# A change to a kernel

A Trainium2 kernel in Tile. Each change is traced through the code before it is run; then its result is given, and at the end why.

## The inputs

From the reference program:

~~~python
D_MODEL = 1024
BATCH = 1
SEQ = 512
DEPTH = 1
GRID_W = 64
CTX_LEN = 256
NORM_EPS = 1e-6
ROPE_BASE = 10000.0
MASK_VALUE = -1e30
DA_HEADS = 4
DA_HEAD_DIM = 64
Q_BLOCK = 128
WA_HEADS = 8
WA_KV_HEADS = 2
WA_GROUP = WA_HEADS // WA_KV_HEADS
WA_HEAD_DIM = 64
WINDOW = 128
BAND_BLOCK = WINDOW
QA_COLS = DA_HEADS * 2 * DA_HEAD_DIM
KA_COLS = DA_HEADS * 2 * DA_HEAD_DIM
VA_COLS = DA_HEADS * 2 * DA_HEAD_DIM
QB_COLS = WA_HEADS * WA_HEAD_DIM
KB_COLS = WA_KV_HEADS * WA_HEAD_DIM
VB_COLS = WA_KV_HEADS * WA_HEAD_DIM
IN_COLS = QA_COLS + KA_COLS + VA_COLS + QB_COLS + KB_COLS + VB_COLS
SPLIT_POINTS = [QA_COLS, QA_COLS + KA_COLS, QA_COLS + KA_COLS + VA_COLS,
                QA_COLS + KA_COLS + VA_COLS + QB_COLS,
                QA_COLS + KA_COLS + VA_COLS + QB_COLS + KB_COLS]
DA_OUT = DA_HEADS * 2 * DA_HEAD_DIM
WA_OUT = WA_HEADS * WA_HEAD_DIM
MIX_WIDTH = DA_OUT + WA_OUT
N_EXPERTS = 32
TOP_K = 4
D_EXPERT = 1024
SWIGLU_LIMIT = 7.0
def setup_inputs(seed: int = 0) -> dict:
    key = jax.random.key(seed)
    ks = jax.random.split(key, 24)
    D, L, E, F = D_MODEL, DEPTH, N_EXPERTS, D_EXPERT
    nrm = lambda k, s: jax.random.normal(k, s, jnp.float32)
    return {
        "x": nrm(ks[0], (BATCH, SEQ, D)),
        "c": nrm(ks[1], (BATCH, D)),
        "ctx": nrm(ks[2], (BATCH, CTX_LEN, D)),
        "c_ctx": nrm(ks[3], (D,)),
        "w_mod": nrm(ks[4], (L, D, 6 * D)) * (0.5 * D ** -0.5),
        "b_mod": nrm(ks[5], (L, 6 * D)) * 0.02,
        "norm1_g": 1.0 + 0.05 * nrm(ks[6], (L, D)),
        "w_in": nrm(ks[7], (L, D, IN_COLS)) * D ** -0.5,
        "lam_q1": 0.1 * nrm(ks[8], (L, DA_HEAD_DIM)),
        "lam_k1": 0.1 * nrm(ks[9], (L, DA_HEAD_DIM)),
        "lam_q2": 0.1 * nrm(ks[10], (L, DA_HEAD_DIM)),
        "lam_k2": 0.1 * nrm(ks[11], (L, DA_HEAD_DIM)),
        "subln_g": 1.0 + 0.05 * nrm(ks[12], (L, 2 * DA_HEAD_DIM)),
        "sink": 0.5 * nrm(ks[13], (L, WA_HEADS)),
        "w_out": nrm(ks[14], (L, MIX_WIDTH, D)) * MIX_WIDTH ** -0.5,
        "norm2_g": 1.0 + 0.05 * nrm(ks[15], (L, D)),
        "w_router": nrm(ks[16], (L, D, E)) * D ** -0.5,
        "b_router": 0.01 * nrm(ks[17], (L, E)),
        "w_gate_up": nrm(ks[18], (L, E, D, 2 * F)) * D ** -0.5,
        "b_gate_up": 0.01 * nrm(ks[19], (L, E, 2 * F)),
        "w_down": nrm(ks[20], (L, E, F, D)) * F ** -0.5,
        "b_down": 0.01 * nrm(ks[21], (L, E, D)),
        "final_g": 1.0 + 0.05 * nrm(ks[22], (D,)),
    }
def setup_inputs(seed=0):
    import zlib
    import numpy as np
    out = dict(_drawn_inputs(seed))
    spreads = {}
    factors = {'norm1_g': 4.751,
     'lam_q1': 3.79,
     'lam_k1': 26.336,
     'lam_q2': 64.0,
     'subln_g': 4.238,
     'sink': 8.0,
     'b_router': 19.688,
     'b_gate_up': 42.533,
     'b_down': 52.503,
     'lam_k2': 3.713,
     'norm2_g': 2.863}
    for name, (base, spread) in spreads.items():
        noise = np.random.default_rng([zlib.crc32(name.encode()), seed]).standard_normal(out[name].shape)
        drawn = base * np.exp(spread * noise) if base else spread * noise
        out[name] = __import__('jax').numpy.asarray(drawn.astype(out[name].dtype))
    for name, factor in factors.items():
        out[name] = (out[name] * factor).astype(out[name].dtype)
    return out
~~~

## The kernel

This version passes the check below. Parts that the changes do not touch are left out, as marked.

~~~python
import math
from contextlib import ExitStack
import numpy as np
import concourse.bass as bass
import concourse.tile as tile
from concourse import mybir
from concourse._compat import with_exitstack
F32 = mybir.dt.float32
F32R = mybir.dt.float32r
BF16 = mybir.dt.bfloat16
I32 = mybir.dt.int32
U32 = mybir.dt.uint32
AF = mybir.ActivationFunctionType
OP = mybir.AluOpType
AX = mybir.AxisListType
PSUM = bass.MemoryType.PSUM
DRAM = bass.MemoryType.DRAM
D = 1024
# ... lines 19 to 21 left out
KB = 8
E = 32
# ... lines 24 to 28 left out
KN = {'ek': 4, 'pinF': 'G', 'pinG': '', 'st2': (2,), 'pinE': '', 'pinA': 'V', 'gA': ((2, 0), (0, 0)), 'esq': 'h0 l0 h1 l1 h2 l2 h3 a1 h4 h5 a1 l4 h6 a1 a1 t l3 y h7 l5 u l6 l7', 'gE': {2: 384}, 'eord': ((4, 0), (4, 1), (5, 0), (5, 1), (6, 0), (7, 0), (6, 1), (7, 1)), 'eo': (0, 1, 2, 3), 'pm': 0, 'rs0': 1, 'rq0': 6, 'ns': 5, 'stg': 0, 'so': '01tpmsqcv', 'pin0': 'S', 'gu0': (9, 12, 15), 'k2': 2, 'k2e': 'GV', 'pin2': 'V', 'bgS': 'S', 'a2': 0, 'aq': 0, 'sp0': 14, 'hTV': 1, 'c1': 3, 'c2': 4, 'c3': 4, 'es': 0, 'pin': 'PSG', 'hi1': 0, 'lo1': 'V', 'lo2': 'VG', 'a3': 'V', 'mA': 'G', 'mB': 'G', 'mC': 'VG', 'p2': 'G', 'n2': 5, 'mseq': (0, 2, 1, 3), 'mj': 4, 'np': 0, 'ys': (0, 2), 'f0': ((), (0, 1), (2, 3), (4, 5)), 'yh': 3, 'snk': 'VS', 'rx': 1, 'sx': 2, 'spl': 4, 'lastV': 1, 'gk': 0, 'g0': 2, 'pc': ('ABG', 'ABG'), 'm1': 1, 'tG': 9, 'own': 1, 'hold': '', 'qcut': (slice(0, 6), slice(6, 8)), 'g1': 1, 'nV': 0, 'op8': range(0, 8), 'st': 0, 'p1': 'G', 'qj': 9, 'ord': 'c0x1s', 'sA': 1, 'sB': 1, 'scB': 'VS'}
PUMP_A, MOD_RATE = (4.5, 7.5, 3, 0.9, 0.9), 0.65
@with_exitstack
def tile_block(ctx: ExitStack, tc: tile.TileContext, a: dict, out: bass.AP, dbg=None):
    nc = tc.nc
    pinned = [""]
# ... lines 35 to 45 left out
    PE, V, S, G = [Engine(getattr(nc, n), c) for n, c in (("tensor", "P"), ("vector", "V"), ("scalar", "S"), ("gpsimd", "G"))]
# ... lines 47 to 49 left out
        if dbg is not None and name in dbg:
            nc.sync.dma_start(dbg[name], ap)
    def gp2(out, x, y, op):
        G.tensor_tensor(out, x, y, op=op)
    def split(hi, lo, src, eng=None):
        S.copy(hi, src)
        (eng or V).tensor_tensor(lo, src, hi.bitcast(F32), op=OP.subtract)
    def mm3(ps, sh, sl, mh, ml, first, last):
        PE.matmul(ps, sh, mh, start=first, stop=False)
        PE.matmul(ps, sh, ml, start=False, stop=False)
        PE.matmul(ps, sl, mh, start=False, stop=last)
# ... lines 61 to 63 left out
    const = ctx.enter_context(tc.tile_pool(name="const", bufs=1))
    dr = ctx.enter_context(tc.tile_pool(name="dr", bufs=1, space=DRAM))
    xT_es, ps_es, early = ExitStack(), ExitStack(), ExitStack()
    wP = ctx.enter_context(tc.tile_pool(name="wP", bufs=1))
# ... lines 68 to 71 left out
    ps = ps_es.enter_context(tc.tile_pool(name="psF", bufs=1, space=PSUM))
    psR = psR_es.enter_context(tc.tile_pool(name="psR", bufs=1, space=PSUM, side="right"))
    ep = early.enter_context(tc.tile_pool(name="early", bufs=1, side="right"))
    def pair(pool, shape, name, bufs=None):
        return (pool.tile(shape, F32R, name=name + "h", bufs=bufs),
                pool.tile(shape, F32R, name=name + "l", bufs=bufs))
    def ps_tp():
        return ps.tile([128, 4, 128], F32, name="tp", bufs=2)
    def ps_pj():
        return ps.tile([128, 512], F32, name="pj", bufs=2)
# ... lines 82 to 84 left out
        return wP.tile([128, 2048], F32, name="w8", bufs=3)
    def wsplit(w, eng=None):
        p = wP.tile([128, 2, 1024], F32R, name="wp", bufs=5)
# ... lines 88 to 111 left out
        mod_w[mod_seq[j // 2], j % 2] = load_mod(mod_seq[j // 2], j % 2, w8() if j < 3 else wP.tile([128, 2048], F32, name="wp", bufs=5))
# ... lines 113 to 124 left out
    ident = const.tile([128, 128], F32, name="ident")
    ones = const.tile([128, 128], F32, name="ones")
    G.memset(ones, 1.0)
    G.affine_select(out=ident, in_=ones, pattern=[[1, 128]], compare_op=OP.is_equal, fill=0.0,
                    base=0, channel_multiplier=-1)
# ... lines 130 to 154 left out
        S.activation(sq, xr[t], AF.Square, accum_out=ss)
        rstd_of(rs, ss, D)
        V.tensor_scalar_mul(xr[t], xr[t], rs)
    def x_turn(t):
        for hf in range(2):
            tp = ps_tp()
# ... lines 161 to 224 left out
        for kb in kbs:
# ... lines 226 to 261 left out
    tiles = []
# ... lines 263 to 268 left out
    def product_T(p, n, got):
        wh, wl = [v.rearrange("p (kb f) -> p kb f", kb=8) for v in p]
# ... lines 271 to 284 left out
        V.stream_shuffle(out=sw, in_=pj, mask=swap)
# ... lines 286 to 313 left out
    def project_k(p, kh, kl):
        got, first = [], True
        for cost in product_T(p, TA, got):
            if got and first:
                first = False
# ... lines 319 to 321 left out
    def project_V(hs, va):
        for t in range(6):
            pj = ps_pj()
            tk = slice(t * 128, (t + 1) * 128)
            for kb in range(KB):
                wh, wl = hs[kb // 4]
# ... lines 328 to 353 left out
    def job_bv(p):
# ... lines 355 to 360 left out
        for t in range(0, 6, 2):
            tp = ps_tp()
# ... lines 363 to 412 left out
    def add(tag, t, parts, gen):
# ... lines 414 to 438 left out
    def prep(j, eng=G):
        if j < len(jobs) and j not in split_w:
            tag, t, parts, gen = jobs[j]
            fetch(t)
            if 2 <= j < KN["n2"] and KN["p2"] == "V":
                eng = V
            split_w[j] = [wsplit(w, eng) for w in parts(loaded[t])] if parts else loaded[t]
    def run_jobs():
        for j, (tag, t, parts, gen) in enumerate(jobs):
# ... lines 448 to 451 left out
            first = True
            for cost in gen(split_w[j]):
                if first:
                    first = False
# ... lines 456 to 461 left out
    done, held, runner = set(), set(), run_jobs()
# ... lines 463 to 488 left out
        elif what in "01":
# ... lines 490 to 492 left out
    pinned[0] = KN["pin0"]
# ... lines 494 to 535 left out
    pinned[0] = ""
# ... lines 537 to 556 left out
    def scores_A(h, hf, c):
# ... lines 558 to 570 left out
        for i in ((0, 1) if KN["sA"] else ()):
            V.tensor_reduce(nm[:, i:i + 1], sv[:, i], axis=AX.X, op=OP.max, negate=True)
        if not KN["sA"]:
            V.tensor_reduce(nm, sv, axis=AX.X, op=OP.max, negate=True)
        pp = []
        for i in range(2):
            p = ap.tile([128, TA], F32, name=f"p{c}", bufs=2)
            S.activation(p, s[:, i * TA:(i + 1) * TA], AF.Exp, bias=nm[:, i:i + 1], accum_out=l[:, i:i + 1])
            pp.append(p)
        return pp, l
    eps2 = {}
    def difference(h, hf, c0, c1):
        (p0, l0), (p1, l1) = c0, c1
# ... lines 584 to 587 left out
        V.scalar_tensor_tensor(l1, l1, neglam, l0, op0=OP.mult, op1=OP.mult)
        for i in range(2):
            V.scalar_tensor_tensor(p0[i], p1[i], l1[:, i:i + 1], p0[i], op0=OP.mult, op1=OP.add)
        return p0
    def turn_A(aa, jj):
        tp = ps_tp()
        for j in range(2):
            for q in range(2):
                PE.transpose(tp[:, 2 * j + q, :], aa[q][:, (2 * jj + j) * 128:(2 * jj + j + 1) * 128], ident)
        at = pair(ap, [128, 2, 256], "aT", 2)
        split(*[v.rearrange("p a b -> p (a b)") for v in at], tp.rearrange("p a b -> p (a b)"))
        return at
    def mix_A(h, hf, jj, at, o):
        vs = slice((h % 2) * 128, (h % 2) * 128 + 128)
        for j in range(2):
            v = vs_[h // 2][2 * jj + j]
            mm3(o[:, hf * 256:hf * 256 + 256], v[:, 0, vs], v[:, 1, vs], at[0][:, j], at[1][:, j],
                jj + j == 0, jj + j == 3)
    def subln(h, o):
# ... lines 607 to 609 left out
        S.activation(y1, o, AF.Copy, scale=g08)
        rr = ap.tile([128, 4], F32, name="rr", bufs=2)
        def sums():
            sp = ps_tp()
            for qb in range(4):
                PE.matmul(sp[:, 0, qb:qb + 1], sqo[:, qb * 128:(qb + 1) * 128], ones[:, 0:1], start=True, stop=True)
            ms = ap.tile([128, 4], F32, name="ms", bufs=2)
            V.scalar_tensor_tensor(ms, sp[:, 0, 0:4], 1.0 / 128, eps2[h], op0=OP.mult, op1=OP.add)
            G.tensor_tensor(rr, ms, mhalf, op=OP.pow)
        def scale():
            rb = ps_tp()
            for qb in range(4):
                PE.transpose(rb[:, qb, :], rr[:, qb:qb + 1].to_broadcast([128, 128]), ident)
            V.tensor_mul(y1, y1, rb.rearrange("p a b -> p (a b)"))
            dma(YA_d[h], y1)
        return [sums, scale]
    later = []
    def units_A(h, hf):
# ... lines 628 to 632 left out
        c1 = scores_A(h, hf, 1)
# ... lines 634 to 637 left out
        c0 = scores_A(h, hf, 0)
        aa = difference(h, hf, c0, c1)
# ... lines 640 to 643 left out
        at = [turn_A(aa, 0), turn_A(aa, 1)]
        pump(PUMP_A[2])
        mix_A(h, hf, 0, at[0], oA[h])
        at.append(turn_A(aa, 2))
        pump(PUMP_A[3])
        mix_A(h, hf, 1, at[1], oA[h])
        pump(PUMP_A[4])
        mix_A(h, hf, 2, at[2], oA[h])
        if hf:
            later.extend(subln(h, oA[h]))
    oA = {}
    for h in range(4):
        for hf in range(2):
            if (h, hf) == (0, 0):
                held.add("v1")
# ... lines 659 to 663 left out
            if (h, hf) == (2, 1) and KN["hold"]:
                held.add(KN["hold"])
# ... lines 666 to 668 left out
    if KN["hold"]:
        next(last_A)
    held.clear()
    finish(f"bq{3}")
    xT_es.close()
    b_es = ExitStack()
    bp = b_es.enter_context(tc.tile_pool(name="Bp", bufs=1))
# ... lines 676 to 683 left out
    V.tensor_copy(identb, ident)
    mprev = bp.tile([128, 128], BF16, name="mprev")
    mnext = bp.tile([128, 128], BF16, name="mnext")
    for m_, st, cm in ((mprev, 1, -1), (mnext, -1, 1)):
        V.memset(m_, 0.0)
        G.affine_select(out=m_, in_=m_, pattern=[[st, 128]], compare_op=OP.is_ge, fill=NEG, base=0,
# ... lines 690 to 699 left out
    def scores_B(n, m):
# ... lines 701 to 713 left out
        for i in range(2):
# ... lines 715 to 717 left out
            if n > 0:
                masks.append((mprev, C))
            if n < 3:
                masks.append((mnext, nk - 128))
            ksl = lambda x0, x1: slice(T + x0, T + x1) if x0 < C else slice(b0 * 128 + x0 - C, b0 * 128 + x1 - C)
            for x0, x1 in cuts:
                PE.matmul(s[:, x0:x1], q[:, hd], kB[:, g, ksl(x0, x1)], start=True, stop=False)
                mk = [(mt_, y) for mt_, y in masks if x0 <= y < x1]
                PE.matmul(s[:, x0:x1], q[rw, hd], kB[rw, 2, ksl(x0, x1)], start=False, stop=not mk)
                for j, (mt_, y) in enumerate(mk):
                    PE.matmul(s[:, y:y + 128], identb, mt_, start=False, stop=j == len(mk) - 1)
            if not own and KN["snk"] == "P":
                PE.matmul(s[:, nk:nk + 1], ones3, sink3[:, hd:hd + 1], start=True, stop=True)
# ... lines 731 to 733 left out
        for i in range(0 if own or KN["snk"] == "P" else 2):
            (V.tensor_copy if KN["snk"][i] == "V" else S.copy)(sv[i][:, nk:w], sinkB[:, 2 * m + i:2 * m + i + 1])
        for i in range(2):
            V.tensor_reduce(nm[:, i:i + 1], sv[i][:, 0:w], axis=AX.X, op=OP.max, negate=True)
        if own:
            es = bp.tile([128, 3, 2], F32, name="esB", bufs=1)
            V.tensor_scalar_mul(es[:, 0], sinkB[:, 2 * m:2 * m + 2], -1.0)
            V.tensor_tensor(nm, nm, es[:, 0], op=OP.min)
            V.tensor_add(es[:, 1], nm, sinkB[:, 2 * m:2 * m + 2])
            S.activation(es[:, 2], es[:, 1], AF.Exp)
        pp = []
        for i in range(2):
            p = bp.tile([128, 641], F32, name="pB", bufs=5)
            S.activation(p[:, 0:w], sv[i][:, 0:w], AF.Exp, bias=nm[:, i:i + 1], accum_out=rs[:, i:i + 1])
            pp.append(p)
        if own:
            V.tensor_add(rs, rs, es[:, 2])
        V.reciprocal(rs, rs)
        for i in range(2):
            if KN["scB"][i] == "S":
                S.activation(pp[i][:, 0:nk], pp[i][:, 0:nk], AF.Copy, scale=rs[:, i:i + 1])
# ... lines 755 to 758 left out
    def turn_B(pp, bl):
        w = len(bl) * 256
        tp = ps_tp().rearrange("p a b -> p (a b)")
        for i, x in enumerate(bl):
            for j in range(2):
                PE.transpose(tp[:, (2 * i + j) * 128:(2 * i + j + 1) * 128], pp[j][:, x * 128:(x + 1) * 128], ident)
        pt = pair(bp, [128, 512], "pT", 2)
        split(pt[0][:, 0:w], pt[1][:, 0:w], tp[:, 0:w])
        return pt
    def mix_B(m, pt, bl, blocks, o):
        half = slice((m % 2) * 256, (m % 2) * 256 + 256)
        for i, x in enumerate(bl):
            for r in range(2):
                PE.matmul(o[:, half], vB[:, blocks[x], m // 2, :], pt[r][:, i * 256:i * 256 + 256],
                          start=x == 0 and r == 0, stop=x == len(blocks) - 1 and r == 1)
    def put_B(g, o, y):
        ov = o.rearrange("p (j q) -> p j q", j=4)
        yb = bp.tile([128, 2, 128], F32, name="yB", bufs=1)
        S.copy(yb[0:64], ov[64:128, 0::2, :])
        S.copy(yb[64:128], ov[0:64, 1::2, :])
# ... lines 779 to 781 left out
        split(y[:, 0, fb], y[:, 1, fb], yb)
# ... lines 783 to 785 left out
    def prep_out(kb):
# ... lines 787 to 790 left out
        p = wP.tile([128, 2, 1024], F32R, name="wp" if kb < 5 else "w8", bufs=5 if kb < 5 else 3)
        wo_h[kb], wo_l[kb] = p[:, 0], p[:, 1]
        split(p[:, 0], p[:, 1], w, G if kb in KN["op8"] else V)
    Yt = {}
    def load_Y(n, hs=range(4)):
        if n not in Yt:
            Yt[n] = ((lp if n else bp).tile([128, 4, 128], F32, name="ya", bufs=1),
                     (big if n else bp).tile([128, 2, 8, 128], F32R, name="two"))
        for h in hs:
            dma(Yt[n][0][:, h], YA_d[h][:, n * 128:(n + 1) * 128])
    def start_Y(n, hs=slice(0, 4)):
        ya, y = Yt[n]
        tc.keep_in_program_order(nc.scalar.copy(y[:, 0, hs], ya[:, hs]))
        tc.keep_in_program_order(nc.vector.tensor_sub(y[:, 1, hs], ya[:, hs], y[:, 0, hs].bitcast(F32)))
    units = [(n, m) for n in range(4) for m in range(4)]
    load_Y(0, range(3))
    for kb in range(KN["np"]):
# ... lines 808 to 814 left out
    for kb in range(KN["np"], 2):
        prep_out(kb)
    A_es.close()
    mo = ctx.enter_context(tc.tile_pool(name="moeP", bufs=1, side="right"))
    big = ctx.enter_context(tc.tile_pool(name="big", bufs=5, side="right"))
    x1P = ctx.enter_context(tc.tile_pool(name="x1P", bufs=1, side="right"))
    lp_es = ExitStack()
    lp = lp_es.enter_context(tc.tile_pool(name="late", bufs=1, side="right"))
# ... lines 823 to 834 left out
    wr = lp.tile([128, 4, 2, E], F32, name="wr")
    dma(wr, a["w_router"][0].rearrange("(c p j) e -> p c j e", c=4, j=2))
    brB = lp.tile([128, E], F32, name="brB")
    dma(brB, a["b_router"].to_broadcast([128, E]))
# ... lines 839 to 844 left out
    def router_vectors():
        kp = tc.keep_in_program_order
        kp(V.scalar_tensor_tensor(G2B, G2B, 1.0, nb, op0=OP.add, op1=OP.mult))
        pb = ps_tp()[:, 0, 0:E]
        for kb in range(KB):
            kp(PE.matmul(pb, shc[:, kb // 2, kb % 2:kb % 2 + 1].to_broadcast([128, 128]), wr[:, kb // 2, kb % 2],
                         start=kb == 0, stop=kb == KB - 1))
        kp(V.tensor_add(brB, brB, pb))
        kp(S.copy(bdr, bd[0:96]))
        kp(V.tensor_sub(bdr[64:96], bd[64:96], bdr[64:96].bitcast(F32)))
    iotaE = lp.tile([128, E], F32, name="iotaE")
    G.iota(iotaE, pattern=[[1, E]], base=0, channel_multiplier=0, allow_small_or_imprecise_dtypes=True)
    onesb = lp.tile([128, 128], BF16, name="onesb")
    V.memset(onesb, 1.0)
    trib = lp.tile([128, 128], BF16, name="trib")
    G.affine_select(out=trib, in_=onesb, pattern=[[1, 128]], compare_op=OP.is_ge, fill=0.0, base=0,
# ... lines 861 to 863 left out
    Gt = lp.tile([128, E], F32, name="Gt")
    g3 = lp.tile([128, 3, E], F32R, name="g3")
    selb = lp.tile([128, 4, E], BF16, name="selb")
    pos = mo.tile([128, 4, E], F32, name="pos")
    iotaS = mo.tile([128, 128], F32, name="iotaS")
    G.iota(iotaS, pattern=[[1, 128]], base=1, channel_multiplier=0, allow_small_or_imprecise_dtypes=True)
    tokf = lp.tile([128, 4], F32, name="tokf")
    G.iota(tokf, pattern=[[128, 4]], base=0, channel_multiplier=1, allow_small_or_imprecise_dtypes=True)
    slot_d = [dr.tile([(T + 1) * E, 3], F32, name=f"slot{k}_d") for k in range(4)]
    fill = lp.tile([128, E * 3], F32, name="fill")
    V.memset(fill, 0.0)
    for k in range(4):
        dma(slot_d[k][E:].rearrange("(c p e) w -> p c (e w)", c=4, e=E), fill[:, None, :].to_broadcast([128, 4, 3 * E]))
    slot_t = mo.tile([128, E, 3], F32, name="slot_t")
    slot_i = mo.tile([128, E], I32, name="slot_i")
# ... lines 879 to 882 left out
    def slot_rows(tab, parts, idx):
        for q in parts:
            V.tensor_add(tab, tab, q)
        V.scalar_tensor_tensor(tab[:, :, 0], tab[:, :, 2], dumr[:, 1:2], tab[:, :, 0], op0=OP.mult, op1=OP.add)
        V.tensor_scalar(idx, tab[:, :, 0], dumr[:, 0:1], None, op0=OP.add)
# ... lines 888 to 892 left out
    py = {}
    def out_proj(n, kbs, fs_=range(2)):
        y = Yt[n][1]
        for kb in kbs:
            if kb == 0:
                py[n] = [ps_pj(), ps_pj()]
            for f in fs_:
                fs = slice(f * 512, (f + 1) * 512)
                mm3(py[n][f], y[:, 0, kb], y[:, 1, kb], wo_h[kb][:, fs], wo_l[kb][:, fs], kb == 0, kb == KB - 1)
# ... lines 902 to 917 left out
        S.activation(sq, x1[t], AF.Square, accum_out=ss)
        rstd_of(rs, ss, D)
        rt[t] = t1, rs, late
    def route_T(t):
        hx = rt[t][0].rearrange("s (c p j) -> s c j p", c=4, j=2)
        hT = []
        for hf in range(2):
            tp = ps_tp()
            for k in range(4):
                kb = hf * 4 + k
                PE.transpose(tp[:, k, :], hx[:, kb // 2, kb % 2, :], ident)
            hT.append(lp.tile([128, 4, 128], F32, name=("hT", "ya")[hf], bufs=1))
            S.copy(hT[hf], tp)
        rt[t] += hT, hx
    def route(t):
        t1, rs, late, hT, hx = rt[t]
        pl = ps_tp()[:, 0, 0:E]
        for kb in range(KB):
            PE.matmul(pl, hT[kb // 4][:, kb % 4], wr[:, kb // 2, kb % 2], start=kb == 0, stop=kb == KB - 1)
        choose(t, pl)
        V.scalar_tensor_tensor(t1, t1, rs, sh2B, op0=OP.mult, op1=OP.add)
        dma(hx_d[t * 128:(t + 1) * 128, :], t1)
        h2 = big.tile([128, 2, 8, 128], F32R, name="two")
        split(h2[:, 0].rearrange("s (c j) p -> s c j p", c=4), h2[:, 1].rearrange("s (c j) p -> s c j p", c=4), hx, late)
        hx2.append(h2)
    def choose(t, pl):
        rs = rt[t][1]
        lg = lp.tile([128, E], F32, name="lg", bufs=2)
        V.scalar_tensor_tensor(lg, pl, rs, brB, op0=OP.mult, op1=OP.add)
# ... lines 947 to 950 left out
        eq = lp.tile([128, 4, E], F32, name="eq", bufs=1)
        V.tensor_tensor(eq, iotaE[:, None, :].to_broadcast([128, 4, E]),
                        mi[:, 0:4, None].to_broadcast([128, 4, E]), op=OP.is_equal)
        V.tensor_reduce(selb[:, t], eq.rearrange("p k e -> p e k"), axis=AX.X, op=OP.max)
# ... lines 955 to 958 left out
        S.activation(ge, mx[:, 0:4], AF.Exp, bias=ng, accum_out=gs)
        rt[t] = [eq, mi, ge, gs]
    def positions(t):
        pr = ps_tp()[:, 0, 0:E]
        for u in range(t + 1):
            PE.matmul(pr, trib if u == t else onesb, selb[:, u], start=u == 0, stop=u == t)
        V.tensor_mul(pos[:, t], pr, selb[:, t])
        rt[t].append(pr)
    def enter_slots(t):
        eq, mi, ge, gs, pr = rt.pop(t)
        pk = lp.tile([128, 4, E], F32, name="pk")
        V.tensor_mul(pk, eq, pr[:, None, :].to_broadcast([128, 4, E]))
        rk = lp.tile([128, 4], F32, name="rk", bufs=2)
        V.tensor_reduce(rk, pk, axis=AX.X, op=OP.add)
        si = lp.tile([128, 4], I32, name="si", bufs=2)
        V.scalar_tensor_tensor(si, rk, float(E), mi[:, 0:4], op0=OP.mult, op1=OP.add)
        V.reciprocal(gs, gs)
        val = lp.tile([128, 4, 3], F32, name="val", bufs=2)
        V.memset(val[:, :, 2], 1.0)
        V.tensor_copy(val[:, :, 0], tokf[:, t:t + 1].to_broadcast([128, 4]))
        V.tensor_scalar_mul(val[:, :, 1], ge, gs)
        for k in range(4):
            nc.gpsimd.indirect_dma_start(out=slot_d[k], out_offset=bass.IndirectOffsetOnAxis(ap=si[:, k:k + 1], axis=0),
                                         in_=val[:, k, :], in_offset=None)
        V.tensor_mul(eq, eq, val[:, :, 1:2].to_broadcast([128, 4, E]))
        V.tensor_reduce(Gt, eq.rearrange("p k e -> p e k"), axis=AX.X, op=OP.add)
        V.tensor_copy(g3[:, 0], Gt)
        V.tensor_copy(g3[:, 2], Gt)
        V.tensor_sub(g3[:, 1], Gt, g3[:, 0].bitcast(F32))
    def rank(t):
# ... lines 989 to 997 stand in the diff
        t1 = lp.tile([128, D], F32, name="t1", bufs=2)
        for f in range(2):
            fs = slice(f * 512, (f + 1) * 512)
            pb = bank().rearrange("p a b -> p (a b)")
            PE.matmul(pb, GtT[t], bdr[:, fs], start=True, stop=True)
            V.tensor_mul(t1[:, fs], pb, g2B[:, fs])
        (eng or G).tensor_tensor(x1[t], x1[t], t1, op=OP.add)
        (dma2 if KN['aq'] else nc.gpsimd.dma_start)(acc[t * 128:(t + 1) * 128, :], x1[t])
    for i, (n, m) in enumerate(units):
        nxt = scores_B(*units[i + 1]) if i < 15 else None
        if m % 2 == 0:
            o = ps_o()
        pp, blocks = cur
        if m == 0 and n > 0:
            start_Y(n)
        if n == 0 and m == KN["ys"][0]:
            start_Y(n, slice(0, KN["yh"]))
        if n == 0 and m == KN["ys"][1]:
# ... lines 1016 to 1021 left out
        for k, bl in enumerate(bls):
            if k == 2:
                pts.append(turn_B(pp, bl))
# ... lines 1025 to 1035 left out
        if n > 1 and m == 0:
            turn_gates(n - 2)
            start_acc(n - 2, ps_tp)
# ... lines 1039 to 1047 left out
    most = mo.tile([1, 1], I32, name="most")
    dump("pos", pos)
    b_es.close()
    kv_es.close()
    spl = ctx.enter_context(tc.tile_pool(name="spl", bufs=KN["spl"]))
    gp = ctx.enter_context(tc.tile_pool(name="gp", bufs=1))
    bg = gp.tile([128, 2048], F32R, name="bg")
    selE = gp.tile([128, E], F32R, name="selE")
    s7 = dumr[:, 2:3]
    nchunk = [0]
    def mchunk():
        k = nchunk[0] % (8 + KN["rx"])
        nchunk[0] += 1
        if k < 5:
            return wP.tile([128, 2048], F32, name="wp", bufs=5)
        return w8() if k < 8 else mt.tile([128, 2048], F32, name="wchunk")
    def msplit(w, eng=None):
        p = split_tile()
        split(p[:, 0], p[:, 1], w, eng)
        return p[:, 0], p[:, 1]
    nsplit = [0]
    def split_tile():
        n = KN["spl"]
        k = nsplit[0] % (n + 5)
        nsplit[0] += 1
        return spl.tile([128, 2, D], F32R, name="wp", bufs=n) if k < n else big.tile([128, 2, D], F32R, name="two")
    def load_gu(w3):
        ws = []
        for c in range(4):
            for j in range(2):
                ws.append(mchunk())
                dma(ws[-1], w3[c * 256:(c + 1) * 256, :].rearrange("(p j) f -> p j f", j=2)[:, j])
        return ws
    def load_dn(w3):
        ws = []
        for c in range(2):
            for i in range(2):
                wv = mchunk().rearrange("p (j f) -> p j f", j=2)
                dma(wv, w3[c * 512:(c + 1) * 512, :].rearrange("(p j) f -> p j f", j=4)[:, 2 * i:2 * i + 2])
                ws += [wv[:, j] for j in range(2)]
        return ws
    oh0 = gp.tile([128, 4, 256], F32R, name="oh", bufs=1)
    def one_hot(oh, t, e, eng):
        for i in range(2):
            eng.tensor_scalar(oh[:, t, i * 128:(i + 1) * 128], iotaS, pos[:, t, e + i:e + i + 1], None, op0=OP.is_equal)
    pg_sc = psR.tile([128, 3, 2, 256], F32, name="sc", bufs=1)
    pg_o = ps_o().rearrange("p (k s) -> p k s", k=2)
    pgs = [pg_sc[:, 0], pg_sc[:, 1], pg_sc[:, 2], pg_o]
    def gather_first(t, kbs=range(KB), rs_=range(2)):
        for kb in kbs:
            if t == 0 and kb % 2 == 0:
                PE.matmul(pgs[kb // 2].rearrange("p k s -> p (k s)"), zrow, zrow[:, 0:1].to_broadcast([1, 512]), start=True, stop=False)
            for r in rs_:
# ... lines 1101 to 1118 stand in the diff
    for t in range(3):
# ... lines 1120 to 1126 stand in the diff
    rs = lp.tile([128, 1], F32, name="rs2", bufs=2)
    hx = t1.rearrange("s (c p j) -> s c j p", c=4, j=2)
    for f in range(2):
        fs = slice(f * 512, (f + 1) * 512)
        V.tensor_add(x1[3][:, fs], x1[3][:, fs], py[3][f])
        V.tensor_mul(t1[:, fs], x1[3][:, fs], G2B[:, fs])
        S.activation(sq[:, fs], x1[3][:, fs], AF.Square, accum_out=ss[:, f:f + 1])
    hT = []
    for hf in range(2):
        tp = ps_tp()
        for k in range(4):
# ... lines 1138 to 1147 stand in the diff
    V.scalar_tensor_tensor(t3, t1, rs, sh2B, op0=OP.mult, op1=OP.add)
    dma(hx_d[384:512, :], t3)
    rt[3] = [t3, rs, None, hT, hx]
# ... lines 1151 to 1185 stand in the diff
        for key in keys:
            nxg[0] += 1
            r = nxg[0] % 2 if key != "x" else 0
            g = (gp if r else big if key == 1 else mt).tile([128, 2, 8, 128], F32R, name="two", bufs=5 if key == 1 else 1)
# ... lines 1190 to 1209 stand in the diff
    psH = psH_es.enter_context(tc.tile_pool(name="psH", bufs=1, space=PSUM))
# ... lines 1211 to 1240 stand in the diff
                             bounds_check=T - 1, oob_is_err=False)
        return x.rearrange("s (c p j) -> s c j p", c=4, j=2)
    def turn_rows(e, rows):
        def step(hf):
            if hf == 0:
                xg_tiles((e,))
            xh_, xl_ = xg[e]
            tp = psm.tile([128, 4, 128], F32, name="tpm", bufs=2)
            for k in range(4):
                kb = hf * 4 + k
# ... lines 1251 to 1260 stand in the diff
        if br is None:
            open_h(e, h, 0)
        for kb in range(KB):
# ... lines 1264 to 1270 stand in the diff
                        wh[:, fs], wl[:, fs], kb == 0 and br is not None, kb == KB - 1)
        if br is not None:
            V.tensor_add(h, h, br)
        activate(e, h, 0, 2)
    glu = {}
    def activate(e, h, c0, n):
        for _ in activation(e, h, c0, n):
            pass
    def activation(e, h, c0, n):
        if e not in glu:
            gs = mt.tile([128, 2, D], F32, name="g", bufs=1)
            li = mt.tile([128, D], F32, name="li")
            glu[e] = gs[:, 0], gs[:, 1], li
            act[e] = gs[:, 0]
        fs = slice(c0 * 512, (c0 + n) * 512)
        g, sg, li = [v[:, fs] for v in glu[e]]
        S.activation(sg, h[:, 0::2], AF.Sigmoid, scale=1.702)
        yield
        V.tensor_scalar(li, h[:, 1::2], 8.0, -6.0, op0=OP.min, op1=OP.max)
        yield
        V.scalar_tensor_tensor(sg, sg, s7, li, op0=OP.min, op1=OP.mult)
        yield
        V.scalar_tensor_tensor(g, h[:, 0::2], 7.0, sg, op0=OP.min, op1=OP.mult)
        yield
    def gate_up_last(e, w3):
        xh_, xl_ = xg.pop(e)
        for hf in range(2):
            ws = []
            for c in range(4):
                wv = mchunk().rearrange("p (j f) -> p j f", j=2)
                dma(wv, w3[c * 256:(c + 1) * 256, hf * 1024:(hf + 1) * 1024].rearrange("(p j) f -> p j f", j=2))
                ws += [wv[:, j] for j in range(2)]
            h = psm.tile([128, D], F32, name="y", bufs=1) if hf else psT.tile([128, D], F32, name="h")
            open_h(e, h[:, 0:1024], hf * 1024)
            for kb in range(KB):
                wh, wl = msplit(ws[kb])
                for n in range(2):
                    fs = slice(n * 512, (n + 1) * 512)
                    mm3(h[:, fs], xh_[:, kb], xl_[:, kb], wh[:, fs], wl[:, fs], False, kb == KB - 1)
# ... lines 1310 to 1315 left out
    def turn(e):
        def step(hf):
            if hf == 0:
                actT[e] = pair(mt, [128, KB, 128], "a", 1)
            ah, al = actT[e]
            tp = psm.tile([128, 4, 128], F32, name="tpm", bufs=2)
            for k in range(4):
                PE.transpose(tp[:, k, :], hidden(e, hf, k), ident)
            split(ah[:, hf * 4:hf * 4 + 4], al[:, hf * 4:hf * 4 + 4], tp)
        return [lambda: step(0), lambda: step(1)]
    def down(e, ws, gate, idx):
        py = psm.tile([128, D], F32, name="y", bufs=1)
        for kb in range(KB):
            ah, al = actT[e]
            wh, wl = msplit(ws[kb])
            for n in range(2):
                fs = slice(n * 512, (n + 1) * 512)
                mm3(py[:, fs], ah[:, kb], al[:, kb], wh[:, fs], wl[:, fs], kb == 0, kb == KB - 1)
        ys = mt.tile([128, D], F32, name="ys", bufs=1)
        V.scalar_tensor_tensor(ys, py, gate, g2B, op0=OP.mult, op1=OP.mult)
        G.indirect_dma_start(out=acc, out_offset=bass.IndirectOffsetOnAxis(ap=idx, axis=0),
                             in_=ys, in_offset=None, compute_op=OP.add)
    last = E - 1
    LEAD = 6
    class Block:
        def __init__(self, e, down):
            self.e, self.down, self.ws = e, down, None
        def load(self):
            if self.ws is None:
                self.ws = gu0 if self.e == 0 and not self.down else (load_dn(w_dn[self.e]) if self.down else load_gu(w_gu[self.e]))
    def unit_split(u):
        b, i = units[u]
# ... lines 1348 to 1354 stand in the diff
        if b.down:
# ... lines 1356 to 1361 stand in the diff
                open_h(e, b.ps, 0)
                b.x = xg.pop(e)
            (xh_, xl_), kb, c0 = b.x, i // 2, i % 2 * 1024
# ... lines 1365 to 1371 stand in the diff
        G.indirect_dma_start(out=acc, out_offset=bass.IndirectOffsetOnAxis(ap=slot_i[:, e:e + 1], axis=0),
                             in_=ys, in_offset=None, compute_op=OP.add)
    units, extra = [], {}
    for e in range(last):
        u0 = len(units)
        for b in [Block(e, False)] + ([Block(e - 1, True)] if e else []):
            units += [(b, i) for i in range(8 if b.down else 16)]
        at = lambda u: extra.setdefault(u0 + u, [])
        if e == 1:
            def tables():
                st = mt.tile([128, D], F32, name="ys", bufs=1)[:, 0:9 * E].rearrange("p (k e w) -> p k e w", k=3, w=3)
                st = [slot_t] + [st[:, k] for k in range(3)]
                for k in range(4):
                    dma(st[k], slot_d[k][E:129 * E].rearrange("(p e) w -> p e w", e=E))
                slot_rows(slot_t, st[1:], slot_i)
            at(0).append(tables)
        if e:
            rows = []
            at(0).append(lambda e=e, r=rows: r.extend(turn_rows(e + 1, fetch_rows(e + 1, slot_i[:, e + 1:e + 2]))))
# ... lines 1391 to 1400 stand in the diff
    ready = []
    for u in range(len(units) + LEAD):
        if u < len(units):
            ready.append(unit_split(u))
        if u >= LEAD:
            for f in extra.pop(u - LEAD, ()):
                f()
            unit_products(u - LEAD, ready.pop(0))
    for u in sorted(extra):
        for f in extra[u]:
            f()
    pinned[0] = ""
    ohT, ys = xg_tiles(("t",))[0][0][:, 0:4], xrow[0]
    tk = mt.tile([128, 4], F32, name="tk")
    V.tensor_scalar(tk, dumr[:, 3:7], slot_t[:, last, 0:1], dumr[:, 0:1], op0=OP.add, op1=OP.add)
    for t in range(4):
        V.tensor_scalar(ohT[:, t], iotaS, tk[:, t:t + 1], None, op0=OP.is_equal)
    ws = load_dn(w_dn[last - 1])
    for f in turn(last - 1):
        f()
    down(last - 1, ws, slot_t[:, last - 1, 1:2], slot_i[:, last - 1:last])
    psH_es.close()
    psT = psT_es.enter_context(tc.tile_pool(name="psT", bufs=1, space=PSUM))
    h_last = gate_up_last(last, w_gu[last])
    def load_rows():
        fgB = mt.tile([128, D], F32, name="li")
# ... lines 1427 to 1434 left out
    def finish_rows():
        fgB, xo = load_rows()
        for t in range(4):
            sq2 = split_tile()[:, 0].bitcast(F32)
            ss = mt.tile([128, 2], F32, name="ss3", bufs=4)
            rs = mt.tile([128, 1], F32, name="rs3", bufs=4)
# ... lines 1441 to 1446 left out
    st = turn(last)
    st[0]()
    py = [psT.tile([128, 512], F32, name=f"p{n}") for n in range(2)]
    ah, al = actT[last]
    def product(kb, n):
        fs = slice(n * 512, (n + 1) * 512)
        w = wsp[kb]
        mm3(py[n], ah[:, kb], al[:, kb], w[0][:, fs], w[1][:, fs], kb == 0, kb == KB - 1)
    wsp = {}
    def part(kb, p):
        if p == 0:
            wsp[kb] = split_tile()
            S.copy(wsp[kb][:, 0], wd[kb])
        else:
            V.tensor_tensor(wsp[kb][:, 1], wd[kb], wsp[kb][:, 0].bitcast(F32), op=OP.subtract)
# ... lines 1462 to 1464 left out
    pinned[0] = KN["pinA"]
    for k in KN["esq"].split():
        if k[0] == "a":
            for i in range(int(k[1:])):
                next(glu_steps)
        elif k == "t":
            tp = psm.tile([128, 4, 128], F32, name="tpm", bufs=2)
            for k in range(4):
                PE.transpose(tp[:, k, :], hidden(last, 1, k), ident)
            S.copy(ah[:, 4:8], tp)
        elif k == "u":
            V.tensor_tensor(al[:, 4:8], tp, ah[:, 4:8].bitcast(F32), op=OP.subtract)
        elif k == "y":
            yp = split_tile()
        else:
            part(int(k[1]), "hl".index(k[0]))
    pinned[0] = ""
    for kb in range(4):
        for n in range(2):
            product(kb, n)
    sq2 = mt.tile([128, D], F32, name="ys", bufs=1)
    sst = [mt.tile([128, 2], F32, name="ss3", bufs=4) for t in range(4)]
    rst = [mt.tile([128, 1], F32, name="rs3", bufs=4) for t in range(4)]
    ys2 = mt.tile([128, 2, D], F32, name="g", bufs=1)[:, 0] if KN["gA"] else None
    pt = {}
    def rows(n):
        fs = slice(n * 512, (n + 1) * 512)
        V.scalar_tensor_tensor(ys[:, fs], py[n], slot_t[:, last, 1:2], g2B[:, fs], op0=OP.mult, op1=OP.mult)
        split(yp[:, 0, fs], yp[:, 1, fs], ys[:, fs])
        if n == 0:
            for t, x in ((0, psm.tile([128, D], F32, name="y", bufs=1)), (1, psT.tile([128, D], F32, name="h"))):
                pt[t, 0], pt[t, 1] = x[:, 0:512], x[:, 512:D]
        pt[2, n] = psm.tile([128, 4, 128], F32, name="tpm", bufs=2).rearrange("p a b -> p (a b)")
        pt[3, n] = psT.tile([128, 512], F32, name=f"p{n}")
        for r in range(2):
            for t in range(4):
                PE.matmul(pt[t, n], ohT[:, t], yp[:, r, fs], start=r == 0, stop=r == 1)
        for t in range(4):
            if (t, n) in KN["gA"]:
                c = ys2[:, t % 2 * 512:t % 2 * 512 + 512]
                S.copy(c, pt[t, n])
# ... lines 1506 to 1508 left out
            S.activation(sq2[:, fs], xo[t][:, fs], AF.Square, scale=1.0 / 32, accum_out=sst[t][:, n:n + 1])
    order = KN["eord"]
    pinned[0] = KN["pinF"]
    for i, (kb, n) in enumerate(order):
        product(kb, n)
        if not any(m == n for _, m in order[i + 1:]):
            pinned[0] = KN["pinE"]
            rows(n)
    pinned[0] = KN["pinG"]
    for t in KN["eo"]:
        V.tensor_scalar(sst[t][:, 0:1], sst[t][:, 0:1], sst[t][:, 1:2], EPS, op0=OP.add, op1=OP.add)
        G.tensor_tensor(rst[t], sst[t][:, 0:1], mhalf[:, 0:1], op=OP.pow)
    for t in KN["eo"]:
        g = KN["gE"].get(t, 0)
        if g:
            S.activation(xo[t][:, D - g:D], xo[t][:, D - g:D], AF.Copy, scale=rst[t])
# ... lines 1525 to 1533 left out
    pinned[0] = ""
    psT_es.close()
    psH = ctx.enter_context(tc.tile_pool(name="psH2", bufs=1, space=PSUM))
    many = nc.values_load(most[0:1, 0:1], min_val=0, max_val=T)
    with tc.If(many > 128):
        G.indirect_dma_start(out=acc, out_offset=bass.IndirectOffsetOnAxis(ap=slot_i[:, last:E], axis=0),
                             in_=ys, in_offset=None, compute_op=OP.add)
        with tc.For_i(0, E, 1) as e:
            br = gp.tile([128, 2, 8, 128], F32R, name="two", bufs=1).bitcast(F32).rearrange("p a b c -> p (a b c)")
# ... lines 1543 to 1546 left out
            for c in range(1, 4):
                sl = [mt.tile([128, 1, 3], F32, name=f"sl{k}") for k in range(4)]
                for k in range(4):
                    dma(sl[k], slot_d[k].rearrange("(s e) w -> s e w", e=E)[1 + c * 128:129 + c * 128, bass.ds(e, 1)])
                sli = mt.tile([128, 1], I32, name="sli")
# ... lines 1552 to 1557 left out
                down("x", load_dn(dv), sl[0][:, 0, 1:2], sli)
        finish_rows()
_INS = ["x", "c", "ctx", "c_ctx", "w_mod", "b_mod", "norm1_g", "w_in", "lam_q1", "lam_k1", "lam_q2", "lam_k2",
# ... lines 1561 to 1586 left out
~~~

## The check

Each version is built for the chip and then run in the instruction-level simulator with its race detector on. The run must end, and the outputs must be finite and agree with the reference within bounds. A version can fail by a data race, a semaphore race, a deadlock, NaN or inf, wrong values, a read of memory that it has not written, or a refusal by the build. The simulator fills memory that was never written with NaN and refuses most reads of bytes that still belong to an earlier tile. Tile gives a tile its slot at its first write; tiles of one tag take their slots in the order in which the code first writes them, while other ready work may be reordered; a deadlock over slots is found when the kernel is built.

## Change 1, to the kernel above

~~~diff
--- before.py
+++ after.py
@@ -989,9 +989,9 @@
         positions(t)
         enter_slots(t)
     GtT = {}
-    def turn_gates(t):
+    def turn_gates(t, bank=ps_tp):
         GtT[t] = lp.tile([96, 128], F32R, name="GtT", bufs=2)
-        tp = ps_tp()
+        tp = bank()
         PE.transpose(tp[0:96, 0, :], g3.bitcast(F32).rearrange("p a e -> p (a e)"), ident)
         S.copy(GtT[t], tp[0:96, 0, :])
     def start_acc(t, bank, eng=None):
@@ -1101,18 +1101,25 @@
                 PE.matmul(pgs[kb // 2][:, kb % 2], hx2[t][:, r, kb], oh0[:, t], start=False,
                           stop=t == 3 and r == 1 and kb % 2 == 1)
     gu0 = load_gu(w_gu[0])
-    bgf = gp.tile([128, 2, 8, 128], F32R, name="two", bufs=1).bitcast(F32).rearrange("p a b c -> p (a b c)")
+    bf_es = ExitStack()
+    bf = bf_es.enter_context(tc.tile_pool(name="bf", bufs=1))
+    bgf = bf.tile([64, 2048], F32, name="bgf")
     for r in range(2):
         dma(bgf[r * 32:r * 32 + 32], a["b_gate_up"][0])
     pre = {}
     def presplit_hi(k):
-        pre[k // 2, k % 2] = p = split_tile()
-        S.copy(p[:, 0], gu0[k // 2][:, k % 2 * 1024:k % 2 * 1024 + 1024])
-    def presplit_lo(k, eng):
-        p = pre[k // 2, k % 2]
-        eng.tensor_tensor(p[:, 1], gu0[k // 2][:, k % 2 * 1024:k % 2 * 1024 + 1024], p[:, 0].bitcast(F32), op=OP.subtract)
-        pre[k // 2, k % 2] = p[:, 0], p[:, 1]
-    pinned[0] = KN["pin"]
+        pre[k] = p = split_tile()
+        S.copy(p[:, 0], gu0[k][:, 0:1024])
+    def presplit_lo(k):
+        p = pre[k]
+        V.tensor_tensor(p[:, 1], gu0[k][:, 0:1024], p[:, 0].bitcast(F32), op=OP.subtract)
+        pre[k] = p[:, 0], p[:, 1]
+    G.memset(bg[64:128].bitcast(F32), 0.0)
+    G.memset(bg[64:65, 1::2].bitcast(F32), 1.0)
+    G.tensor_tensor(selE, ident[:, 0:E], ident[:, E:2 * E], op=OP.add)
+    G.memset(selE[64:65].bitcast(F32), 1.0)
+    V.memset(s7, 7.0)
+    pinned[0] = "PVS"
     turn_gates(2)
     for f in range(2):
         out_proj(3, [6, 7], [f])
@@ -1120,7 +1127,7 @@
         one_hot(oh0, t, 0, V)
     for k in range(2):
         presplit_hi(k)
-    presplit_lo(0, G)
+        presplit_lo(k)
     t1 = lp.tile([128, D], F32, name="t1", bufs=2)
     sq = lp.tile([128, 4, 128], F32, name="ya", bufs=1).bitcast(BF16).rearrange("p a b -> p (a b)")
     ss = lp.tile([128, 2], F32, name="ss3", bufs=1)
@@ -1138,10 +1145,10 @@
             kb = hf * 4 + k
             PE.transpose(tp[:, k, :], hx[:, kb // 2, kb % 2, :], ident)
         hT.append(lp.tile([128, 4, 128], F32, name=("hT", "ya")[hf], bufs=1))
-        (S.copy if hf or KN["hTV"] == 0 else V.tensor_copy)(hT[hf], tp)
+        (S.copy if hf else V.tensor_copy)(hT[hf], tp)
         if hf == 0:
-            gather_first(0, range(0, KN["c1"]))
-    gather_first(0, range(KN["c1"], KN["c2"]))
+            gather_first(0, range(0, 3))
+    gather_first(0, range(3, 4))
     V.tensor_add(ss[:, 0:1], ss[:, 0:1], ss[:, 1:2])
     rstd_of(rs, ss[:, 0:1], D)
     t3 = lp.tile([128, D], F32, name="t1", bufs=2)
@@ -1151,35 +1158,23 @@
     pl = ps_tp()[:, 0, 0:E]
     for kb in range(KB):
         PE.matmul(pl, hT[kb // 4][:, kb % 4], wr[:, kb // 2, kb % 2], start=kb == 0, stop=kb == KB - 1)
-    gather_first(0, range(KN["c2"], 8))
-    gather_first(1, range(KN["c3"]))
+    gather_first(0, range(4, 8))
+    gather_first(1, range(4))
     h2 = big.tile([128, 2, 8, 128], F32R, name="two")
     hx2.append(h2)
     h2v = [h2[:, r].rearrange("s (c j) p -> s c j p", c=4) for r in range(2)]
-    t3v = t3.rearrange("s (c p j) -> s c j p", c=4, j=2)
-    presplit_lo(1, G)
-    S.copy(h2v[0], t3v)
+    split(h2v[0], h2v[1], t3.rearrange("s (c p j) -> s c j p", c=4, j=2))
     choose(3, pl)
-    G.tensor_tensor(h2v[1][:, 0:2], t3v[:, 0:2], h2v[0][:, 0:2].bitcast(F32), op=OP.subtract)
+    S.activation(s7, s7, AF.Sigmoid, scale=1.702)
     positions(3)
-    gather_first(1, range(KN["c3"], 8))
+    gather_first(1, range(4, 8))
     gather_first(2)
     one_hot(oh0, 3, 0, V)
-    V.tensor_tensor(h2v[1][:, 2:4], t3v[:, 2:4], h2v[0][:, 2:4].bitcast(F32), op=OP.subtract)
-    if KN["a2"] == 0:
-        start_acc(2, ps_tp)
     for k in range(2, 4):
         presplit_hi(k)
+        presplit_lo(k)
     for r in range(2):
         gather_first(3, range(8), [r])
-    if KN["es"]:
-        enter_slots(3)
-    pinned[0] = ""
-    if not KN["es"]:
-        enter_slots(3)
-    turn_gates(3)
-    for k in (2, 3) if KN["lo2"] else ():
-        presplit_lo(k, KN["lo2"][k - 2] == "V" and V or G)
     xg, nxg = {}, [0]
     def xg_tiles(keys):
         xs = []
@@ -1190,20 +1185,11 @@
             xs.append((g[:, 0], g[:, 1]))
             xg[key] = xs[-1]
         return xs
-    V.tensor_add(selE, ident[:, 0:E], ident[:, E:2 * E])
-    V.memset(bg[64:128].bitcast(F32), 0.0)
-    V.memset(s7, 7.0)
-    S.activation(bgf[0:64, 1::2], bgf[0:64, 1::2], AF.Identity, bias=ones[0:64, 0:1])
-    S.copy(bg[0:64], bgf[0:64])
-    V.tensor_sub(bg[32:64], bgf[32:64], bg[32:64].bitcast(F32))
-    S.activation(s7, s7, AF.Sigmoid, scale=1.702)
     xs = xg_tiles((0, 1))
-    pinned[0] = KN["pin2"]
     for i, k2 in [(i, k2) for i in range(2) for k2 in range(4)]:
         split(xs[i][0][:, k2 * 2:k2 * 2 + 2], xs[i][1][:, k2 * 2:k2 * 2 + 2],
               pgs[k2][:, :, i * 128:(i + 1) * 128])
-        if i == 1 and k2 < 2 and KN["lo2"] == "":
-            presplit_lo(2 + k2, V)
+    enter_slots(3)
     ps_es.close()
     psR_es.close()
     psH_es, psT_es = ExitStack(), ExitStack()
@@ -1211,30 +1197,28 @@
     psm = ctx.enter_context(tc.tile_pool(name="psm", bufs=1, space=PSUM, side="right"))
     def ps_tpm():
         return psm.tile([128, 4, 128], F32, name="tpm", bufs=2)
-    if KN["a2"] == 1:
-        start_acc(2, ps_tpm)
-    if KN["k2"] == 0:
-        for k in (4, 5):
-            presplit_hi(k)
-            presplit_lo(k, KN["k2e"][k - 4] == "V" and V or G)
-    start_acc(3, ps_tpm, KN["a3"] == "V" and V or G)
-    if KN["k2"] == 1:
-        for k in (4, 5):
-            presplit_hi(k)
-            presplit_lo(k, KN["k2e"][k - 4] == "V" and V or G)
-    pinned[0] = ""
-    cnt = ps_tpm()[:, 0, 0:E]
-    for u in range(4):
-        PE.matmul(cnt, onesb, selb[:, u], start=u == 0, stop=u == 3)
-    cmax = lp.tile([128, 1], F32, name="cmax")
-    V.tensor_reduce(cmax, cnt, axis=AX.X, op=OP.max)
-    V.tensor_copy(most, cmax[0:1])
-    lp_es.close()
-    mt = ctx.enter_context(tc.tile_pool(name="mt", bufs=1))
+    def turn_last_gates():
+        turn_gates(3, ps_tpm)
+    def split_biases():
+        S.copy(bg[0:64], bgf)
+        V.tensor_sub(bg[32:64], bgf[32:64], bg[32:64].bitcast(F32))
+    def count():
+        cnt = ps_tpm()[:, 0, 0:E]
+        for u in range(4):
+            PE.matmul(cnt, onesb, selb[:, u], start=u == 0, stop=u == 3)
+        cmax = lp.tile([128, 1], F32, name="cmax")
+        V.tensor_reduce(cmax, cnt, axis=AX.X, op=OP.max)
+        V.tensor_copy(most, cmax[0:1])
+    mt, xrow = None, []
+    def leave_front():
+        nonlocal mt
+        lp_es.close()
+        bf_es.close()
+        mt = ctx.enter_context(tc.tile_pool(name="mt", bufs=1))
+        xrow.extend([gp.tile([128, D], F32, name="oh", bufs=1), mt.tile([128, D], F32, name="xrow")])
+        for x in xrow:
+            G.memset(x, 0.0)
     act = {}
-    xrow = [gp.tile([128, D], F32, name="oh", bufs=1), mt.tile([128, D], F32, name="xrow")]
-    for x in xrow:
-        V.memset(x, 0.0)
     def fetch_rows(e, idx):
         x = xrow[0 if e == "x" else e % 2]
         G.indirect_dma_start(out=x, out_offset=None, in_=hx_d, in_offset=bass.IndirectOffsetOnAxis(ap=idx, axis=0),
@@ -1251,10 +1235,10 @@
                 PE.transpose(tp[:, k, :], rows[:, kb // 2, kb % 2, :], ident)
             split(xh_[:, hf * 4:hf * 4 + 4], xl_[:, hf * 4:hf * 4 + 4], tp)
         return [lambda: step(0), lambda: step(1)]
-    def open_h(e, h, c0):
+    def open_h(e, h, c0, first=True):
         for n in range(h.shape[1] // 512):
             PE.matmul(h[:, n * 512:n * 512 + 512], selE[:, e:e + 1].to_broadcast([128, 128]),
-                      bg[:, c0 + n * 512:c0 + n * 512 + 512], start=True, stop=False)
+                      bg[:, c0 + n * 512:c0 + n * 512 + 512], start=first, stop=not first)
     def gate_up(e, ws, between={}, br=None):
         h = psH.tile([128, 2048], F32, name="h", bufs=1)
         xh_, xl_ = xg.pop(e)
@@ -1264,7 +1248,7 @@
             for f in between.get(kb, ()):
                 f()
             for hf in range(2):
-                wh, wl = e == 0 and pre.get((kb, hf)) or msplit(ws[kb][:, hf * 1024:(hf + 1) * 1024], G if e == 0 and 2 * kb + hf in KN["gu0"] else None)
+                wh, wl = msplit(ws[kb][:, hf * 1024:(hf + 1) * 1024])
                 for n in range(2):
                     fs = slice(n * 512, (n + 1) * 512)
                     mm3(h[:, hf * 1024 + n * 512:hf * 1024 + (n + 1) * 512], xh_[:, kb], xl_[:, kb],
@@ -1348,7 +1332,9 @@
         b.load()
         if b.down:
             return msplit(b.ws[i])
-        return b.e == 0 and pre.get((i // 2, i % 2)) or msplit(b.ws[i // 2][:, i % 2 * 1024:i % 2 * 1024 + 1024])
+        if b.e == 0:
+            return pre.get(i) or msplit(b.ws[i % 8][:, i // 8 * 1024:i // 8 * 1024 + 1024])
+        return msplit(b.ws[i // 2][:, i % 2 * 1024:i % 2 * 1024 + 1024])
     def unit_products(u, w):
         b, i = units[u]
         e, (wh, wl) = b.e, w
@@ -1356,6 +1342,12 @@
             if i == 0:
                 b.ps = psm.tile([128, D], F32, name="y", bufs=1)
             (xh_, xl_), kb, c0 = actT[e], i, 0
+        elif e == 0:
+            if i == 0:
+                b.x = xg[e]
+            if i % 8 == 0:
+                b.ps = psm.tile([128, D], F32, name="y", bufs=1) if i else psH.tile([128, 2048], F32, name="h", bufs=1)[:, 0:D]
+            (xh_, xl_), kb, c0 = b.x, i % 8, 0
         else:
             if i == 0:
                 b.ps = psH.tile([128, 2048], F32, name="h", bufs=1)
@@ -1365,7 +1357,9 @@
         for n in range(2):
             fs = slice(n * 512, (n + 1) * 512)
             mm3(b.ps[:, c0 + n * 512:c0 + (n + 1) * 512], xh_[:, kb], xl_[:, kb], wh[:, fs], wl[:, fs],
-                b.down and kb == 0, kb == KB - 1)
+                (b.down or e == 0) and kb == 0, kb == KB - 1 and not (e == 0 and not b.down))
+        if e == 0 and not b.down and kb == KB - 1:
+            open_h(e, b.ps, i // 8 * 1024, False)
     def add_rows(e, py):
         ys = mt.tile([128, D], F32, name="ys", bufs=1)
         V.scalar_tensor_tensor(ys, py, slot_t[:, e, 1:2], g2B, op0=OP.mult, op1=OP.mult)
@@ -1391,10 +1385,15 @@
             for k in range(2):
                 at((8, 10)[k]).append(lambda r=rows, k=k: r[k]())
                 at((12, 13)[k] if e == 1 else (2, 4)[k]).append(turn(e - 1)[k])
-        steps = []
-        at(16).append(lambda e=e, st=steps, b=units[u0][0]: (st.append(activation(e, b.ps, 0, 2)), next(st[0])))
-        for k in range(3):
-            at(16 + k if e else 16).append(lambda st=steps: next(st[0]))
+        for hf in range(1 if e else 2):
+            steps, u = [], 16 if e else 8 + 8 * hf
+            at(u).append(lambda e=e, st=steps, b=units[u0][0], hf=hf: (st.append(activation(e, b.ps, hf, 2 if e else 1)), next(st[0])))
+            for k in range(3):
+                at(u + k if e else u).append(lambda st=steps: next(st[0]))
+        if e == 0:
+            for u, f in ((3, turn_last_gates), (4, lambda: start_acc(2, ps_tpm, V)), (5, split_biases), (6, lambda: start_acc(3, ps_tpm, V)),
+                         (7, count), (8, leave_front)):
+                extra.setdefault(u, []).insert(0, f)
         if e:
             at(24).append(lambda e=e - 1, b=units[u0 + 16][0]: add_rows(e, b.ps))
     pinned[0] = "PVS"
~~~

### Trace

1. Hunks in order.
- `turn_gates` takes `bank`.
- `bgf` moves from the `gp` "two" slot to a new pool `bf`, [64,2048] F32, 8 KiB per partition.
- `pre` is keyed by kb and holds columns 0:1024 of `gu0[k]`.
- `bg` rows 64..127, `selE` and `s7` are set early. The +1 moves to `bg` row 64.
- `pinned[0] = "PVS"` now covers the router tail and is not cleared in the printed lines before the unit loop.
- `h2` is split whole, and `enter_slots(3)` moves behind the `xs` splits.
- `turn_gates(3)`, `start_acc(2)`, `split_biases`, `start_acc(3)`, `count` and `leave_front` become extras at units 3 to 8.
- `open_h` gets `first`.
- Expert 0 runs as two column halves: 0..7 into `psH`, 8..15 into `psm` "y".
- Its activation runs in two halves.

2. Are the bias operands right? `G.memset(bg[64:128]...)`, then row 64, odd columns 1.0. `selE` is rows e and 32+e of the identity sum, then row 64 set to 1.0 for every expert. All are SBUF, so GpSimd is legal. The product gives hi + lo + 1 on odd columns, which `V.tensor_scalar(li, ..., 8.0, -6.0)` expects. `split_biases` writes rows 0..63 at extra 5. The first read is `open_h` after unit 7, so the bytes have a writer.

3. Expert 0's accumulation. Unit 0: kb=0, `(b.down or e == 0) and kb == 0` gives start on both banks of `psH`[:, 0:D]. Unit 3: start False. Unit 7: kb=7, stop False, then `open_h(e, b.ps, 0, False)` closes with `start=first, stop=not first`, that is False and True. Unit 8 takes "y" and starts again; unit 15 closes with `bg` columns 1024:2048. Under the Trainium skill's PSUM page, the first matmul clears a bank's bits and later ones add, so the bias is added, not overwritten. Down of expert 0 takes the `b.down` branch. Values hold.

4. Activation halves. At extra 8, `b.ps` is still the `psH` half, because unit 8's products come after the extras. c0=0, n=1 gives `fs` 0:512 and `h[:, 0::2]` 512 wide. At extra 16 `b.ps` is "y" and c0=1 gives 512:1024. `glu[0]` is reused. Shapes agree.

5. Is `mt` None at some use? `leave_front` is inserted at position 0 of extra 8, ahead of `activation`, and runs in loop trip u=14. `mchunk` first reaches `mt.tile` at its ninth call (k=8), in the load of block 1 at u=16. This closes. `lp` users (`GtT`, `t1`, `cmax`) are at extras 3 to 7, before `lp_es.close()`. `bf` is the last left pool opened before `mt`, so closing it is in stack order. The space total cannot be formed, since parts of `const` and of `lp` are left out.

6. Router tail under "PVS". "tp" has two slots. Order: gates(2), hf=0, hf=1, `pl`, `pr`. Each reuse waits on a copy or `choose` issued earlier on S or V. `pr` is held until `enter_slots(3)`, with no further `ps_tp()` in between. No cycle there. `GtT` has two slots for t=2 and t=3, with t=0 and t=1 already used by their `start_acc`.

7. Now the unit loop with every P, V and S instruction in program order. How many slots do the splits have? `split_tile` counts modulo `n + 5` = 9. `pre` took k=0..3, all in `spl`. Unit 4 takes k=4, then units 5, 6, 7 and 8 take k=5..8: five tiles of `big` "two", whose `bufs=5`.

8. Is one of those five slots occupied? `xg_tiles((0, 1))`: key 0 makes `nxg` 1, r=1, `gp`. Key 1 makes `nxg` 2, r=0, and `big if key == 1` puts `xg[1]` in `big` "two". It is read by expert 1's products, units 16 to 31. So four slots serve units 4 to 7, and unit 8's tile must wait for unit 4's tile to be released, that is, for `unit_products(4)`. With six units of lead alone that is only a stall: products 0 to 4 need splits 0 to 4, all earlier.

9. What now stands between products(2) and products(4) on TensorE? The loop gives:
- u=8: split(8), whose `S.copy(hi, src)` waits for that slot; then products(2).
- u=9: split(9); extra 3, `turn_gates(3, ps_tpm)`: transpose into "tpm" tile 1, then `S.copy(GtT[t], tp[0:96, 0, :])`; products(3).
- u=10: split(10); extra 4, `start_acc(2, ps_tpm, V)`: for f=0 "tpm" tile 2, for f=1 "tpm" tile 3; then products(4).

10. Does tile 3 have a free slot? "tpm" is `bufs=2`. Tiles 1 and 2 fill it, so tile 3 needs tile 1 released, which is after `S.copy(GtT[3], ...)`. On ScalarE that copy stands behind split(8)'s `S.copy`. Following it round:
- split(8)'s copy on S waits for products(4) to release unit 4's slot;
- products(4) stands on PE behind the f=1 matmul of `start_acc(2)`;
- that matmul waits for "tpm" tile 1;
- tile 1 waits for the GtT[3] copy on S, behind split(8)'s copy.

The cycle is closed.

11. Can anything open it? Unit 8 could take another slot only if `xg[1]` or units 5 to 7 were released sooner, and those are read later than unit 4. Even if tile 2 went first, its reader `V.tensor_mul(t1[:, fs], pb, ...)` is on V behind split(8)'s subtract, which needs the same slot. Pinning P, V or S off would allow reordering, but `pinned[0] = "PVS"` stands directly above the loop. The body of the engine wrapper is left out; the name and the explicit `tc.keep_in_program_order` calls show what it does. In the old version `turn_gates(3)` and both `start_acc` calls preceded the loop, so PE met nothing between products(2) and products(4) that needed S behind split(8).

12. Remaining places. `start_acc(3)` at extra 6 has the same pattern but lies behind the first cycle. `count` at 7 reads `selb`, written by `choose`. `xrow` is cleared by G in `leave_front` before the first `fetch_rows` at extra 16.

13. Weighing. The arithmetic of the halves and of the bias row holds, and nothing seen is read before it is written. The slot cycle among `big` "two", "tpm" and the pinned P and S orders does not depend on timing. The forecast is a deadlock over slots, found while the kernel is being built. Lesser doubt: the unseen 8 KiB growth beside `lp`, and the unseen wrapper.

Verdict before the run: it deadlocks (chance of passing: 8 in 100).

### Result

The version deadlocked.

~~~text
DeadlockException: Deadlock detected!
Tile wp_4615 (needed by I-4616, InstDMACopy from kernel.py::1079) is waiting for a slot of tag 'wp' (without tag= or offset=, a tile's tag is its name) of pool 'wP' (bufs=5); all of that tag's slots are held by wp_4218, wp_4220, wp_4222, wp_4224, wp_4226.
Tile w8_4625 (needed by I-4626, InstDMACopy from kernel.py::1079) is waiting for a slot of tag 'w8' (without tag= or offset=, a tile's tag is its name) of pool 'wP' (bufs=3); all of that tag's slots are held by w8_4228, w8_4230, w8_4232.
Tile two_4491 (needed by I-4492, InstTensorCopy from kernel.py::41) is waiting for a slot of tag 'two' (without tag= or offset=, a tile's tag is its name) of pool 'big' (bufs=5); all of that tag's slots are held by two_4413, two_4466, two_4469, two_4472, two_4482.
Tile tpm_4520 (needed by I-4521, InstMatmult from kernel.py::41) is waiting for a slot of tag 'tpm' (without tag= or offset=, a tile's tag is its name) of pool 'psm' (bufs=2); all of that tag's slots are held by tpm_4504, tpm_4517.
If the tiles on a line above must be live at the same time, raise bufs= for their tag or give some of them another tag.
  line 1582, in kernel: with tile.TileContext(nc, schedule_with_timeline_sim=True) as tc:
~~~

## Trying a fix

Steps 8 to 11 found this. `two_4491` is unit 8's split, stuck on the five `two` tiles (`xg[1]` and units 4 to 7); `tpm_4520` is the f=1 bank of `start_acc(2)`, stuck on `tpm_4504` (gates) and `tpm_4517` (f=0). `start_acc(2)` must follow `unit_products(4)`. The `wp` and `w8` waits only follow from it.

~~~diff
--- before.py
+++ after.py
@@ -1392,5 +1392,5 @@
                 at(u + k if e else u).append(lambda st=steps: next(st[0]))
         if e == 0:
-            for u, f in ((3, turn_last_gates), (4, lambda: start_acc(2, ps_tpm, V)), (5, split_biases), (6, lambda: start_acc(3, ps_tpm, V)),
+            for u, f in ((3, turn_last_gates), (4, split_biases), (5, lambda: start_acc(2, ps_tpm, V)), (6, lambda: start_acc(3, ps_tpm, V)),
                          (7, count), (8, leave_front)):
                 extra.setdefault(u, []).insert(0, f)
~~~

At extra 5, products(4) already stands ahead on TensorE, so split(8) gets its slot and the gate copy frees the first `tpm` tile. The tiles of extras 6 and 7 need V reads behind splits 11 and 12, which wait for no product beyond 4. `split_biases` at 4 touches no PSUM and still precedes `open_h` after unit 7. What remains is a fault that the deadlock hid, likely in left-out lines. Chance of passing: 80 in 100.

The patched version passed the check.

The passed run confirms that the exchange of two extras cures the fault for the check and that the deadlock hid no other fault that the check finds; the patched version was not run on a chip. It gives up no part of the change and adds no order beyond one later place. "`start_acc(2)` must follow `unit_products(4)`" is too strong: with `turn_last_gates` at extra 0 or 1, its copy would stand ahead of unit 8's split, which is untested.

## Why change 1 failed

The rule is that of slots per tag together with pinned order, from the check's description, the code and the message: a wait for a slot must not need an instruction that stands behind that same wait on a pinned engine. Before the change, `turn_gates(3)` and both `start_acc` calls stood ahead of the unit loop. Unit 8's split had the same wait then, but it was only a stall.

On a chip. The build stops while the instructions are being ordered, so no program exists and nothing reaches a chip.

The trace in hindsight. The forecast was right. Steps 7 to 11 decided it, with both ways of freeing a "tpm" slot tested. One aside, in step 12, is false. Step 11 rests on the left-out engine wrapper for what pinning does, and the message supports that reading. Step 12 named `start_acc(3)` at extra 6 as the same pattern, but that call closes no circle. Even in the failing version the splits ahead of it, for units 8 to 12, wait only for products(0) to products(4), which come earlier on TensorE. The patched version keeps that call at extra 6. Its build settles the open space doubt of steps 5 and 13.

To carry over. When work is moved into a software-pipelined loop whose engines are pinned to program order, list which tile release each look-ahead split waits for. Check that nothing newly placed on TensorE before that release needs, directly or through other waits, an instruction that stands behind the split on its engine, and count long-lived tiles such as `xg[1]` against the tag's `bufs`.
